# A change to a kernel

A Trainium2 kernel in Tile. Each change is traced through the code before it is run; then its result is given, and at the end why.

## The inputs

From the reference program:

~~~python
D_MODEL = 1024
BATCH = 1
SEQ = 1024
DEPTH = 1
CHUNK = 64
Q_BLOCK = 128
D_MIX = D_MODEL
DIFF_HEADS = 4
DIFF_QK_DIM = 64
DIFF_V_DIM = 2 * DIFF_QK_DIM
DIFF_WIDTH = DIFF_HEADS * DIFF_V_DIM
MLA_HEADS = 4
MLA_Q_RANK = 256
MLA_KV_RANK = 128
MLA_NOPE_DIM = 128
MLA_ROPE_DIM = 64
MLA_QK_DIM = MLA_NOPE_DIM + MLA_ROPE_DIM
MLA_V_DIM = 128
MLA_WIDTH = MLA_HEADS * MLA_V_DIM
ROPE_THETA = 10000.0
REL_BUCKETS = 32
REL_MAX_DIST = 128
RMS_EPS = 1e-6
NEG_INF = -1e30
COL_DIFF_Q = DIFF_HEADS * 2 * DIFF_QK_DIM
COL_DIFF_K = DIFF_HEADS * 2 * DIFF_QK_DIM
COL_DIFF_V = DIFF_WIDTH
COL_MLA_CQ = MLA_Q_RANK
COL_MLA_CKV = MLA_KV_RANK
COL_MLA_KR = MLA_ROPE_DIM
COL_GATE = D_MIX
IN_COLS = COL_DIFF_Q + COL_DIFF_K + COL_DIFF_V + COL_MLA_CQ + COL_MLA_CKV + COL_MLA_KR + COL_GATE
kernel_name = "hybrid_diffattn_mla_parallel_heads"
_drawn_inputs = setup_inputs
def setup_inputs(seed: int = 0) -> dict:
    key = jax.random.key(seed)
    ks = jax.random.split(key, 24)
    f32 = jnp.float32
    nrm = lambda k, shape, s: jax.random.normal(k, shape, f32) * s
    gain = lambda k, shape: 1.0 + 0.1 * jax.random.normal(k, shape, f32)
    x = jax.random.normal(ks[0], (BATCH, SEQ, D_MODEL), f32)
    c = jax.random.normal(ks[1], (BATCH, D_MODEL), f32)
    offset = jax.random.randint(ks[2], (BATCH, 1), 0, 1024, dtype=jnp.int32) * CHUNK
    positions = (offset + jnp.arange(SEQ, dtype=jnp.int32)[None, :]).astype(jnp.int32)
    return {
        "x": x,
        "c": c,
        "positions": positions,
        "rel_bias": nrm(ks[3], (REL_BUCKETS, DIFF_HEADS), 0.5),
        "ada_w": nrm(ks[4], (DEPTH, D_MODEL, 3 * D_MODEL), 0.5 * D_MODEL ** -0.5),
        "ada_b": nrm(ks[5], (DEPTH, 3 * D_MODEL), 0.02),
        "norm_g": gain(ks[6], (DEPTH, D_MODEL)),
        "w_in": nrm(ks[7], (DEPTH, D_MODEL, IN_COLS), D_MODEL ** -0.5),
        "diff_q_norm": gain(ks[8], (DEPTH, DIFF_QK_DIM)),
        "diff_k_norm": gain(ks[9], (DEPTH, DIFF_QK_DIM)),
        "diff_lambda": nrm(ks[10], (DEPTH, 4, DIFF_QK_DIM), 0.1),
        "diff_sub_norm": gain(ks[11], (DEPTH, DIFF_V_DIM)),
        "mla_q_a_norm": gain(ks[12], (DEPTH, MLA_Q_RANK)),
        "mla_kv_a_norm": gain(ks[13], (DEPTH, MLA_KV_RANK)),
        "w_uq": nrm(ks[14], (DEPTH, MLA_Q_RANK, MLA_HEADS * MLA_QK_DIM), MLA_Q_RANK ** -0.5),
        "w_uk": nrm(ks[15], (DEPTH, MLA_KV_RANK, MLA_HEADS * MLA_NOPE_DIM), MLA_KV_RANK ** -0.5),
        "w_uv": nrm(ks[16], (DEPTH, MLA_KV_RANK, MLA_HEADS * MLA_V_DIM), MLA_KV_RANK ** -0.5),
        "mla_q_norm": gain(ks[17], (DEPTH, MLA_QK_DIM)),
        "mla_k_norm": gain(ks[18], (DEPTH, MLA_QK_DIM)),
        "w_out": nrm(ks[19], (DEPTH, D_MIX, D_MODEL), D_MIX ** -0.5),
    }
def setup_inputs(seed=0):
    import zlib
    import numpy as np
    out = dict(_drawn_inputs(seed))
    spreads = {}
    factors = {'rel_bias': 3.541,
     'ada_b': 5.018,
     'norm_g': 4.028,
     'diff_q_norm': 8.0,
     'diff_k_norm': 8.0,
     'diff_lambda': 8.0,
     'diff_sub_norm': 4.566,
     'mla_q_a_norm': 8.0,
     'mla_kv_a_norm': 8.0,
     'w_uq': 4.119,
     'w_uk': 4.461,
     'mla_q_norm': 8.0,
     'mla_k_norm': 8.0}
    for name, (base, spread) in spreads.items():
        noise = np.random.default_rng([zlib.crc32(name.encode()), seed]).standard_normal(out[name].shape)
        drawn = base * np.exp(spread * noise) if base else spread * noise
        out[name] = __import__('jax').numpy.asarray(drawn.astype(out[name].dtype))
    for name, factor in factors.items():
        out[name] = (out[name] * factor).astype(out[name].dtype)
    return out
~~~

## The kernel

This version passes the check below. Parts that the changes do not touch are left out, as marked.

~~~python
import math
from contextlib import ExitStack
import concourse.bass as bass
import concourse.tile as tile
from concourse import mybir
from concourse.masks import make_identity
F32 = mybir.dt.float32
F32R = mybir.dt.float32r
I32 = mybir.dt.int32
AF = mybir.ActivationFunctionType
ALU = mybir.AluOpType
AX = mybir.AxisListType
PSUM = bass.MemoryType.PSUM
DRAM = bass.MemoryType.DRAM
P = 128
S = 1024
D = 1024
NT = S // P
KT = D // P
EPS = 1e-6
BIG = 1e30
MAGIC = 12582912.0
THRESH = (1, 2, 3, 4, 5, 6, 7, 8, 12, 16, 23, 32, 46, 64, 91)
LAM_INIT = 0.8 - 0.6 * math.exp(-0.3 * 0)
CQ, CKV, KR = 256, 128, 64
COL_DQ, COL_DK, COL_DV, COL_MLA, COL_G = 0, 512, 1024, 1536, 1984
INV_2PI_LIMBS = 6
W1 = 7
BANKS = {"a": 4, "b": 3, "t": 1}
class Fused:
    def __init__(self, ctx, tc, ins, out, general, tagname, flag=None):
        self.flag = flag
        self.ctx, self.tc, self.nc = ctx, tc, tc.nc
        self.i, self.out = ins, out
        self.general = general
        self.pre = tagname
    def pool(self, ctx, name, bufs=1, **kw):
        return ctx.enter_context(self.tc.tile_pool(name=self.pre + name, bufs=bufs, **kw))
    def mm3(self, out, wh, wl, xh, xl, start, stop):
        t = self.nc.tensor
        t.matmul(out, wh, xh, start=start, stop=False)
        t.matmul(out, wh, xl, start=False, stop=False)
        t.matmul(out, wl, xh, start=False, stop=stop)
    def rstd(self, out, ss, scale, pool):
        a, v = self.nc.scalar.activation, self.nc.vector
        n = out.shape[1]
        x = pool.tile([P, 8], F32, name="rsx", tag="rsv", bufs=4)[:, :n]
        t = pool.tile([P, 8], F32, name="rst", tag="rstt", bufs=4)[:, :n]
        v.tensor_scalar(x, ss, scale, EPS, op0=ALU.mult, op1=ALU.add)
        a(t, x, AF.Ln)
        a(t, t, AF.Exp, scale=-0.5)
        v.scalar_tensor_tensor(x, x, -0.5, t, op0=ALU.mult, op1=ALU.mult)
        v.tensor_tensor(x, x, t, op=ALU.mult)
        v.scalar_tensor_tensor(out, x, 1.5, t, op0=ALU.add, op1=ALU.mult)
    def act_tables(self):
        self.tc.keep_in_program_order(self.nc.scalar.preload_act_table_set("natural_log_exp_and_others"))
    def constants(self):
        nc, i = self.nc, self.i
        c = self.c = self.pool(self.ctx, "const")
        self.eps_t = c.tile([P, 1], F32, name="eps_t")
        nc.vector.memset(self.eps_t, EPS)
        self.ones = c.tile([P, P], F32, name="ones")
        nc.vector.memset(self.ones, 1.0)
        self.ident = c.tile([P, P], F32, name="ident")
        make_identity(nc, self.ident)
        self.ident_r = c.tile([P, P], F32R, name="ident_r")
        nc.vector.tensor_copy(self.ident_r, self.ident)
        d = nc.gpsimd.dma_start
        self.c_col = c.tile([P, KT], F32, name="c_col")
        nc.sync.dma_start(self.c_col, i["c"].rearrange("o (k p) -> p (o k)", p=P))
        self.ng = c.tile([P, KT], F32, name="ng")
        d(self.ng, i["norm_g"].rearrange("o (k p) -> p (o k)", p=P))
        self.adab = c.tile([P, 16], F32, name="adab")
        d(self.adab, i["ada_b"][0:1, 0:2048].rearrange("o (k p) -> p (o k)", p=P))
    def constants_late(self, c, tp):
        nc, i = self.nc, self.i
        v = nc.vector
        d = nc.sync.dma_start
        self.mqa = c.tile([P, 2], F32, name="mqa")
        self.mkva = c.tile([P, 1], F32, name="mkva")
        self.gsub = c.tile([P, 1], F32, name="gsub")
        self.gd = c.tile([P, 64], F32, name="gd")
        self.gm = c.tile([P, 64], F32, name="gm")
        self.gmc = c.tile([P, 1], F32, name="gmc")
        self.nlam = c.tile([P, 1], F32, name="nlam")
        raw = tp("craw")
        gd, gm, gmc, dl = raw[:, 0:64], raw[:, 64:128], raw[:, 128:129], raw[:, 256:512]
        col = lambda x: x.rearrange("o (k p) -> p (o k)", p=P)
        d(self.mkva, col(i["mla_kv_a_norm"]))
        d(self.mqa, col(i["mla_q_a_norm"]))
        d(self.gd, i["diff_q_norm"].to_broadcast([P, 64]))
        d(gd, i["diff_k_norm"].to_broadcast([P, 64]))
        d(self.gm, i["mla_q_norm"][:, P:].to_broadcast([P, 64]))
        d(gm, i["mla_k_norm"][:, P:].to_broadcast([P, 64]))
        d(self.gmc, col(i["mla_q_norm"][:, 0:P]))
        d(gmc, col(i["mla_k_norm"][:, 0:P]))
        d(self.gsub, col(i["diff_sub_norm"]))
        d(dl, i["diff_lambda"].rearrange("o f n -> o (f n)").to_broadcast([P, 256]))
        yield
        for g, other, n in ((self.gd, gd, 64), (self.gm, gm, 192), (self.gmc, gmc, 192)):
            v.scalar_tensor_tensor(g, g, -(float(n) ** -0.5), other, op0=ALU.mult, op1=ALU.mult)
        v.tensor_scalar(self.gsub, self.gsub, 1.0 - LAM_INIT, None, op0=ALU.mult)
        dl = dl.rearrange("p (a b n) -> p a b n", a=2, b=2)
        pr = raw[:, 512:640].rearrange("p (a n) -> p a n", a=2)
        ls = raw[:, 640:642]
        v.tensor_tensor(pr, dl[:, :, 0, :], dl[:, :, 1, :], op=ALU.mult)
        v.tensor_reduce(ls, pr, axis=AX.X, op=ALU.add)
        nc.scalar.activation(ls, ls, AF.Exp)
        v.tensor_tensor(self.nlam, ls[:, 1:2], ls[:, 0:1], op=ALU.subtract)
        v.tensor_scalar(self.nlam, self.nlam, -LAM_INIT, None, op0=ALU.add)
    def rope_tables(self, c, tp):
        nc, i = self.nc, self.i
        v = nc.vector
        self.cc = c.tile([P, NT, 64], F32, name="cc")
        self.sc = c.tile([P, NT, 64], F32, name="sc")
# ... lines 116 to 121 left out
        quarters = [q for n in range(3 if self.general else 2) for t in [tp(f"rope{n}")] for q in range(0, D, 256) for q in [t[:, q : q + 256]]]
        buf = lambda nm: quarters.pop().rearrange("p (t n) -> p t n", t=NT)
        ang = buf("ang")
        v.tensor_tensor(
# ... lines 126 to 130 left out
        def reduce_turns(t):
            v.tensor_scalar(n, t, MAGIC, None, op0=ALU.add)
            v.tensor_scalar(n, n, -MAGIC, None, op0=ALU.add)
            v.tensor_tensor(t, t, n, op=ALU.subtract)
# ... lines 135 to 173 left out
        hpi = c.tile([P, 1], F32, name="hpi")
        v.memset(hpi, math.pi / 2)
        sh = buf("sh")
        ch = buf("ch")
        nc.scalar.activation(sh, ang, AF.Sin, scale=0.5)
        nc.scalar.activation(ch, ab, AF.Sin, scale=-0.5, bias=hpi)
        s2 = n
        v.tensor_tensor(s2, sh, sh, op=ALU.mult)
        for h in range(2):
            v.tensor_scalar(self.cc[:, :, h * 32 : h * 32 + 32], s2, -2.0, 1.0, op0=ALU.mult, op1=ALU.add)
            stt(self.sc[:, :, h * 32 : h * 32 + 32], sh, -2.0 if h == 0 else 2.0, ch, op0=ALU.mult, op1=ALU.mult)
    def prologue(self):
        nc, i, c = self.nc, self.i, self.c
# ... lines 187 to 191 left out
        self.dk_d, self.dq_d = (spill.tile([8, P, S], F32, name=f"d{n}_d") for n in "kq")
        self.mkp_d, self.mqp_d = (spill.tile([4, P, S], F32, name=f"mp{n}_d") for n in "kq")
        self.mk_d, self.mq_d = (spill.tile([4, P, S], F32, name=f"m{n}_d") for n in "kq")
        self.dv_d, self.mv_d = (spill.tile([4, P, NT, P], F32, name=f"{n}v_d") for n in "dm")
        hp = self.pool(self.hctx, "h")
        xp = self.pool(xctx, "x", side="right")
        self.hTh = hp.tile([P, KT, S], F32R, name="hTh")
        xT = [[hp.tile([P, 512], F32, name="xTk", tag="hl", bufs=2 * KT) for _ in range(KT)] for _ in range(2)]
        self.hTl = [[], []]
        self.wctx = ExitStack()
        self.wp = self.pool(self.wctx, "w")
        self.act_tables()
        sc = self.silu_c = c.tile([P, KT], F32, name="silu_c")
        e = c.tile([P, KT], F32, name="e_c")
        a.activation(e, self.c_col, AF.Exp, scale=-1.0)
        v.tensor_scalar(e, e, 1.0, None, op0=ALU.add)
        v.reciprocal(e, e)
        v.tensor_tensor(sc, e, self.c_col, op=ALU.mult)
        ada = i["ada_w"][0].rearrange("(k p) n -> p k n", p=P)[:, :, 0 : 2 * D].rearrange("p k (h n) -> p k h n", h=2)
        x = i["x"][0].rearrange("(t p) n -> p t n", p=P)
        xs, adas = [], []
        unit = [], [], 448
        def load_x(s):
            xt = xp.tile([P, D], F32, name="xt", tag="xt", bufs=NT)
            nc.sync.dma_start(xt, x[:, s, :])
            xs.append(xt)
        def load_ada(k):
            t = xp.tile([P, KT, 2, P], F32, name="ada", tag="ada", bufs=3)
            for h in range(2):
                js = slice(4 * h, 4 * h + 4)
                for g in range(2):
                    nc.sync.dma_start(t[:, js, g, :], ada[:, js, g, k * P : k * P + P])
            adas.append(t)
        self.pctx = ExitStack()
        pt = self.pt = self.pool(self.pctx, "ps0", space=PSUM)
        ss = c.tile([P, NT], F32, name="ssx")
        rs = c.tile([P, NT], F32, name="rsx")
        self.ab = c.tile([P, KT, 2], F32, name="ab_mod")
        def gemv(k):
            ad = adas[k]
            g = xp.tile([P, 2, P], F32, name="gemv", tag="gemv", bufs=2)
            v.tensor_scalar(g, ad[:, 0], sc[:, 0:1], None, op0=ALU.mult)
            for j in range(1, KT):
                v.scalar_tensor_tensor(g, ad[:, j], sc[:, j : j + 1], g, op0=ALU.mult, op1=ALU.add)
            return g
        def modulation(k, g):
            m = pt.tile([P, 512], F32, name="mod", tag="t", bufs=1)
            for h in range(2):
                nc.tensor.matmul(m[:, h : h + 1], g[:, h, :], self.ones[:, 0:1], start=True, stop=True)
            ab = self.ab[:, k, :]
            v.tensor_scalar(ab[:, 0:1], m[:, 1:2], self.adab[:, KT + k : KT + k + 1], 1.0, op0=ALU.add, op1=ALU.add)
            v.tensor_tensor(ab[:, 0:1], ab[:, 0:1], self.ng[:, k : k + 1], op=ALU.mult)
            v.tensor_tensor(ab[:, 1:2], m[:, 0:1], self.adab[:, k : k + 1], op=ALU.add)
        def normed(b):
            for s in range(4 * b, 4 * b + 4):
                junk = xp.tile([P, D], F32, name="junk", tag="junk", bufs=1)
                a.activation(junk, xs[s], AF.Square, accum_out=ss[:, s : s + 1])
                self.rstd(rs[:, s : s + 1], ss[:, s : s + 1], 1.0 / D, c)
                nc.gpsimd.tensor_scalar(xs[s], xs[s], rs[:, s : s + 1], 0.0, op0=ALU.mult, op1=ALU.add)
        def transposed(b, ks, tags):
            ts = [pt.tile([P, 512], F32, name="xT", tag=t, bufs=BANKS[t]) for _, t in zip(ks, tags)]
            for j in range(4):
                for k, t in zip(ks, ts):
                    nc.tensor.transpose(t[:, j * P : j * P + P], xs[4 * b + j][:, k * P : k * P + P], self.ident)
            for k, t in zip(ks, ts):
                if k % 2 == 0:
                    a.copy(xT[b][k], t)
                else:
                    v.tensor_copy(xT[b][k], t)
        def modulated(b, k):
            h32 = xp.tile([P, 512], F32, name="h32", tag="h32", bufs=3)
            sl = slice(512 * b, 512 * b + 512)
            a.activation(h32, xT[b][k], AF.Identity, bias=self.ab[:, k, 1:2], scale=self.ab[:, k, 0:1])
            a.copy(self.hTh[:, k, sl], h32)
            self.hTl[b].append(hp.tile([P, 512], F32R, name="hTl", tag="hl", bufs=2 * KT))
            nc.gpsimd.tensor_tensor(self.hTl[b][k], h32, self.hTh[:, k, sl].bitcast(F32), op=ALU.subtract)
        acc = {}
        def step(k, tokens, after_hi=None):
            n = unit[2]
            hi, lo = unit[0][k], unit[1][k]
            for s in tokens:
                if k == 0:
                    tag = "a" if s < 4 else "b"
                    acc[s] = pt.tile([P, 512], F32, name="u1", tag=tag, bufs=BANKS[tag])
                x = self.hTh[:, k, s * P : s * P + P]
                nc.tensor.matmul(acc[s][:, :n], x, hi, start=k == 0, stop=False)
                nc.tensor.matmul(acc[s][:, :n], x, lo, start=False, stop=False)
            if after_hi is not None:
                after_hi()
            for s in tokens:
                x = self.hTl[s // 4][k][:, (s % 4) * P : (s % 4) * P + P]
                nc.tensor.matmul(acc[s][:, :n], x, hi, start=False, stop=k == KT - 1)
        load_w = lambda k: self.load_rows(unit, COL_MLA, k, pool=True)
        for s in range(4):
            load_x(s)
# ... lines 287 to 293 left out
        spare = lambda nm: xp.tile([P, D], F32, name=nm, tag="xt", bufs=NT)
        late = [self.constants_late(c, spare), self.rope_tables(c, spare)]
        with self.tc.manual_schedule(engines={mybir.EngineType.PE, mybir.EngineType.DVE}):
            g = gemv(0)
            transposed(0, range(KT), "aaaabbbt")
            modulation(0, g)
            g = gemv(1)
            modulated(0, 0)
            step(0, range(4))
            modulation(1, g)
            modulated(0, 1)
            load_ada(2)
            load_w(2)
            step(1, range(4))
            for k in range(KT):
                transposed(1, [k], "b")
                if k < 2:
                    modulated(1, k)
                if k == 1:
                    g = gemv(2)
            modulation(2, g)
            step(0, range(4, W1))
            step(1, range(4, W1))
            load_ada(3)
            load_w(3)
            g = gemv(3)
            for k in range(2, KT):
                if k + 2 < KT:
                    load_ada(k + 2)
                    load_w(k + 2)
                modulated(0, k)
                modulated(1, k)
                if k + 1 < KT:
                    step(k, range(W1), lambda: modulation(k + 1, g))
                else:
                    step(k, range(W1))
                if k + 2 < KT:
                    g = gemv(k + 2)
        for g in late:
            next(g)
        for g in late:
            next(g, None)
        self.act_tables()
# ... lines 337 to 339 left out
        self.lat = {}
        for s in range(W1):
            self.mla_latent(acc[s], s)
        for s in range(W1, NT):
            t = self.bank("t", "u1b")
            for k in range(KT):
                self.unit_mm(t, s, k, unit)
            self.mla_latent(t, s)
    def bank(self, tag, name):
        return self.pt.tile([P, 512], F32, name=name, tag=tag, bufs=BANKS[tag])
    def load_rows(self, unit, col, k, pool=None):
# ... lines 351 to 353 left out
        raw = self.wp.tile([P, 512], F32, name="wraw", tag="wraw", bufs=3)[:, :n]
        nc.sync.dma_start(raw, w[:, k, col : col + n])
        bufs = 10 if self.general else 12
        h = self.wp.tile([P, 512], F32R, name="wh", tag="wh", bufs=bufs)[:, :n]
        l = self.wp.tile([P, 512], F32R, name="wl", tag="wl", bufs=bufs)[:, :n]
        nc.scalar.copy(h, raw)
        (nc.gpsimd if k % 2 or pool else nc.vector).tensor_tensor(l, raw, h.bitcast(F32), op=ALU.subtract)
        hi.append(h)
        lo.append(l)
    def load_unit(self, col, n):
        unit = [], [], n
        for k in range(KT):
            self.load_rows(unit, col, k)
        return unit
    def unit_mm(self, acc, s, k, unit):
        hi, lo, n = unit
        sl = slice(s * P, s * P + P)
        self.mm3(acc[:, :n], self.hTh[:, k, sl], self.hTl[s // 4][k][:, (s % 4) * P : (s % 4) * P + P], hi[k][:, :n], lo[k][:, :n], k == 0, k == KT - 1)
    def evac_qk(self, ps, s, dst, gain):
        nc, v, tmp = self.nc, self.nc.vector, self.tmp
        sq = tmp.tile([P, 512], F32, name="sq", tag="sq", bufs=2)
        nc.scalar.activation(sq, ps, AF.Square)
        ss = tmp.tile([P, 8], F32, name="ss", tag="ss", bufs=2)
        v.tensor_reduce(ss, sq.rearrange("p (g n) -> p g n", g=8), axis=AX.X, op=ALU.add)
        r = tmp.tile([P, 8], F32, name="r", tag="r", bufs=2)
        self.rstd(r, ss, 1.0 / 64, tmp)
        x = tmp.tile([P, 8, 64], F32, name="xn", tag="xn", bufs=2)
        v.tensor_tensor(x, ps.rearrange("p (g n) -> p g n", g=8), r.unsqueeze(2).to_broadcast([P, 8, 64]), op=ALU.mult)
        if gain:
            nc.gpsimd.tensor_tensor(x, x, self.gd.unsqueeze(1).to_broadcast([P, 8, 64]), op=ALU.mult)
        xx = tmp.tile([P, 8, 2, 64], F32R, name="xx", tag="xx", bufs=2)
        nc.scalar.copy(xx[:, :, 0], x)
        v.tensor_tensor(xx[:, :, 1], x, xx[:, :, 0].bitcast(F32), op=ALU.subtract)
        def transpose():
            for b in range(2):
                t = self.pt.tile([P, 4, P], F32R, name="kt", tag="b", bufs=3)
                for j in range(4):
                    nc.tensor.transpose(t[:, j, :], xx[:, 4 * b + j].rearrange("p x n -> p (x n)"), self.ident_r)
                self.spill(dst, 4 * b, s, t, a=b == 0)
        return transpose
    def spill(self, dst, h0, s, t, a=True, scale=None):
        nc = self.nc
        st = self.tmp.tile([P, 4, P], F32, name="st", tag="st", bufs=5)
        src = t.bitcast(F32)
        if scale is not None:
            nc.scalar.activation(st, src, AF.Identity, scale=scale)
        elif a:
            nc.scalar.copy(st, src)
        else:
            nc.vector.tensor_copy(st, src)
        nc.sync.dma_start(dst[h0 : h0 + 4].rearrange("h p t -> p h t")[:, :, s * P : s * P + P], st)
    def evac_v(self, t, s, dst, a):
        st = self.tmp.tile([P, 512], F32, name="vst", tag="vst", bufs=2)
        if a:
            self.nc.scalar.copy(st, t)
        else:
            self.nc.vector.tensor_copy(st, t)
        self.nc.sync.dma_start(dst.rearrange("h p s n -> p h s n")[:, :, s, :], st.rearrange("p (h n) -> p h n", h=4))
    def mla_latent(self, t, s):
        nc, v, a, tmp = self.nc, self.nc.vector, self.nc.scalar, self.tmp
        sq = tmp.tile([P, 512], F32, name="sq", tag="sq", bufs=2)
        ss = tmp.tile([P, 8], F32, name="ss", tag="ss", bufs=2)
        r = tmp.tile([P, 8], F32, name="r", tag="r", bufs=2)
        a.activation(sq[:, 0:CQ], t[:, 0:CQ], AF.Square, accum_out=ss[:, 0:1])
        a.activation(sq[:, CQ:384], t[:, CQ:384], AF.Square, accum_out=ss[:, 1:2])
        v.tensor_scalar(ss[:, 0:1], ss[:, 0:1], CKV / CQ, None, op0=ALU.mult)
        self.rstd(r[:, 0:2], ss[:, 0:2], 1.0 / CKV, tmp)
        lat = tmp.tile([P, 448], F32, name="lat", tag="lat", bufs=NT)
        v.tensor_scalar(lat[:, 0:CQ], t[:, 0:CQ], r[:, 0:1], None, op0=ALU.mult)
# ... lines 423 to 425 left out
    def mla_weights(self):
        nc, v, a, i, tmp = self.nc, self.nc.vector, self.nc.scalar, self.i, self.tmp
        def load(src, n, g, nm):
            raw = tmp.tile([P, 768], F32, name="upraw", tag="upraw", bufs=1)
            nc.sync.dma_start(raw[:, :n], src)
            hi = tmp.tile([P, n], F32R, name=f"{nm}h")
            lo = tmp.tile([P, n], F32R, name=f"{nm}l")
            a.activation(hi, raw[:, :n], AF.Identity, scale=g)
            v.scalar_tensor_tensor(lo, raw[:, :n], g, hi.bitcast(F32), op0=ALU.mult, op1=ALU.subtract)
            return hi, lo
# ... lines 436 to 439 left out
    def rope(self, out, src, nh, s):
        g = self.nc.gpsimd
        t = self.tmp.tile([P, 4, 64], F32, name="rt", tag="rt", bufs=1)[:, :nh, :]
        bc = lambda x: x.unsqueeze(1).to_broadcast([P, nh, x.shape[-1]])
        g.tensor_tensor(t[:, :, 0:32], src[:, :, 32:64], bc(self.sc[:, s, 0:32]), op=ALU.mult)
        g.tensor_tensor(t[:, :, 32:64], src[:, :, 0:32], bc(self.sc[:, s, 32:64]), op=ALU.mult)
        g.tensor_tensor(out, src, bc(self.cc[:, s, :]), op=ALU.mult)
        g.tensor_tensor(out, out, t, op=ALU.add)
    def split(self, hi, lo, src):
        g = self.nc.gpsimd
        g.tensor_scalar(hi, src, 1.0, 0.0, op0=ALU.mult, op1=ALU.add)
        g.tensor_tensor(lo, src, hi.bitcast(F32), op=ALU.subtract)
    def mla_tile(self, s):
        nc, v, a, tmp, pt = self.nc, self.nc.vector, self.nc.scalar, self.tmp, self.pt
        lat = self.lat.pop(s)
        kpe = tmp.tile([P, 1, 64], F32, name="kpe", tag="kpe", bufs=1)
        self.rope(kpe, lat[:, 384:448].unsqueeze(1), 1, s)
        kps = tmp.tile([P, 1], F32, name="kps", tag="kps", bufs=2)
        sq = tmp.tile([P, 512], F32, name="sq", tag="sq", bufs=2)
        a.activation(sq[:, 0:64], kpe[:, 0, :], AF.Square, accum_out=kps)
        nc.gpsimd.tensor_tensor(kpe[:, 0, :], kpe[:, 0, :], self.gm, op=ALU.mult)
        t = pt.tile([P, 3, P], F32, name="ct", tag="b", bufs=3)
        for j in range(3):
            nc.tensor.transpose(t[:, j, :], lat[:, j * P : j * P + P], self.ident)
        ch = tmp.tile([P, 3, P], F32R, name="ch", tag="ch", bufs=1)
        cl = tmp.tile([P, 3, P], F32R, name="cl", tag="cl", bufs=1)
# ... lines 466 to 468 left out
        kn = pt.tile([P, 4, P], F32, name="kn", tag="b", bufs=3)
        self.mm3(kn.rearrange("p h n -> p (h n)"), ch[:, 2], cl[:, 2], *self.wk, True, True)
        ksq = tmp.tile([P, 4, P], F32, name="ksq", tag="sq", bufs=2)
        a.activation(ksq, kn, AF.Square)
        kss = tmp.tile([P, 4], F32, name="kss", tag="kss", bufs=2)
        v.tensor_reduce(kss, ksq, axis=AX.X, op=ALU.add)
        v.tensor_scalar(kss, kss, kps[:, 0:1], None, op0=ALU.add)
        kr = tmp.tile([P, 4], F32, name="krs", tag="krs", bufs=2)
        self.rstd(kr, kss, 1.0 / 192, tmp)
        kf = tmp.tile([P, 4, P], F32, name="kf", tag="kf", bufs=1)
        v.tensor_tensor(kf, kn, kr.unsqueeze(2).to_broadcast([P, 4, P]), op=ALU.mult)
        kp = tmp.tile([P, 4, 64], F32, name="kp", tag="kp", bufs=1)
# ... lines 481 to 483 left out
        kk = tmp.tile([P, 4, 2, 64], F32R, name="kk", tag="kk", bufs=1)
        self.split(kk[:, :, 0], kk[:, :, 1], kp)
        vv = pt.tile([P, 512], F32, name="vv", tag="b", bufs=3)
        self.mm3(vv, ch[:, 2], cl[:, 2], *self.wv, True, True)
        self.evac_v(vv, s, self.mv_d, True)
        qn = tmp.tile([P, 4, P], F32, name="qn", tag="qn", bufs=1)
        qp = tmp.tile([P, 4, 64], F32, name="qp", tag="qp", bufs=1)
        for b in range(2):
            qq = pt.tile([P, 2, 192], F32, name="qu", tag="b", bufs=3)
# ... lines 493 to 496 left out
            qsq = tmp.tile([P, 2, 192], F32, name="qsq", tag="sq", bufs=2)
            a.activation(qsq, qq, AF.Square)
            qss = tmp.tile([P, 2], F32, name="qss", tag="qss", bufs=2)
            v.tensor_reduce(qss, qsq, axis=AX.X, op=ALU.add)
            qr = tmp.tile([P, 2], F32, name="qrs", tag="qrs", bufs=2)
# ... lines 502 to 505 left out
        qe = tmp.tile([P, 4, 64], F32, name="qe", tag="qe", bufs=1)
        self.rope(qe, qp, 4, s)
        qk = tmp.tile([P, 4, 2, 64], F32R, name="qk", tag="qk", bufs=1)
        self.split(qk[:, :, 0], qk[:, :, 1], qe)
        yield
        for dst, src, gain in ((self.mk_d, kf, self.gmc[:, 0:1]), (self.mq_d, qn, None)):
            t = pt.tile([P, 4, P], F32, name="kqt", tag="b", bufs=3)
# ... lines 513 to 516 left out
        for dst, src in ((self.mkp_d, kk), (self.mqp_d, qk)):
            t = pt.tile([P, 4, P], F32R, name="kqp", tag="b", bufs=3)
# ... lines 519 to 521 left out
    def projections(self):
# ... lines 523 to 525 left out
        tiles = [self.mla_tile(s) for s in range(NT)]
# ... lines 527 to 534 left out
        late = []
        def token_unit(unit, evac):
            for s in range(NT):
                t = pt.tile([P, 512], F32, name="u", tag="a", bufs=4)
                for k in range(KT):
                    self.unit_mm(t, s, k, unit)
                late.append(evac(t, s))
                if len(late) > 1:
                    fn = late.pop(0)
                    if fn is not None:
                        fn()
                for step in mla.pop(0):
                    next(step, None)
# ... lines 548 to 554 left out
        for g in range(2):
            hi, lo, _ = self.load_unit(COL_G + 512 * g, 512)
            if g == 0:
# ... lines 558 to 560 left out
                if self.flag is not None:
                    position_flag(nc, self.i, self.flag, self.dp, pt.tile([P, 512], F32, name="pf", tag="t", bufs=1), self.ones)
            for h in range(4):
                sg = self.sgp.tile([P, S], F32, name=f"sg{4 * g + h}")
                self.sg.append(sg)
                hs = slice(h * P, h * P + P)
                for q in range(2):
                    t = pt.tile([P, 512], F32, name="u", tag="a", bufs=4)
# ... lines 569 to 576 left out
    def output_gate(self):
        nc, v, i, dp = self.nc, self.nc.vector, self.i, self.dp
        ada = i["ada_w"][0].rearrange("(k p) n -> p k n", p=P)
        g = self.gate = dp.tile([P, D], F32, name="gate")
        v.memset(g, 0.0)
        nc.gpsimd.dma_start(g[0:1, :], i["ada_b"][0:1, 2048:3072])
        for k in range(KT):
            t = dp.tile([P, D], F32, name="adag", tag="raw", bufs=2)
            nc.sync.dma_start(t, ada[:, k, 2048:3072])
            v.scalar_tensor_tensor(g, t, self.silu_c[:, k : k + 1], g, op0=ALU.mult, op1=ALU.add)
        for q in range(2):
            t = self.pt.tile([P, 512], F32, name="gps", tag="t", bufs=1)
            nc.tensor.matmul(t, self.ones, g[:, q * 512 : q * 512 + 512], start=True, stop=True)
            v.tensor_copy(self.gate[:, q * 512 : q * 512 + 512], t)
    def attention_setup(self):
# ... lines 592 to 595 left out
        mf = dp.tile([P, 256], F32, name="mf", tag="bt", bufs=2)
        v.memset(mf, 0.0)
        v.memset(mf[0:64, 192:256], BIG)
        self.mask = dp.tile([P, 256], F32R, name="mask")
        v.tensor_copy(self.mask, mf)
        rb = dp.tile([32, P], F32, name="rb")
        v.memset(rb, 0.0)
        nc.gpsimd.dma_start(rb[:, 0:4], i["rel_bias"])
        oh = dp.tile([32, 512], F32, name="oh", tag="raw", bufs=2)
        nc.gpsimd.dma_start(oh, i["cst"][0:32, 0:512])
        self.J = dp.tile([P, P], F32, name="J")
        nc.gpsimd.dma_start(self.J, i["cst"][:, 512:640])
        t = self.pt.tile([P, 512], F32, name="bv", tag="t", bufs=1)
        nc.tensor.matmul(t, rb, oh, start=True, stop=True)
        vec = dp.tile([4, 512], F32, name="vec", tag="raw", bufs=2)
        v.tensor_copy(vec, t[0:4, :])
        self.vec_d = self.pool(self.rctx, "dram", space=DRAM).tile([4, 512], F32, name="vec_d")
        nc.gpsimd.dma_start(self.vec_d, vec)
    def head_bias(self, h, ps):
        nc, v, dp = self.nc, self.nc.vector, self.dp
        rev = dp.tile([P, 256], F32, name="rev", tag="bt", bufs=2)
# ... lines 617 to 621 left out
        b = dp.tile([P, 256], F32, name="b", tag="bt", bufs=2)
        v.tensor_copy(b, t[:, 0:256])
        v.memset(b[0:64, 192:256], BIG)
        bh = dp.tile([P, 256], F32R, name="bh", tag="bh", bufs=1)
        bl = dp.tile([P, 256], F32R, name="bl", tag="bl", bufs=1)
        self.split(bh, bl, b)
        return [bh, bl]
    def load_split(self, src, hi, lo):
        raw = self.dp.tile([P, S], F32, name="raw", tag="raw", bufs=2)
        self.nc.sync.dma_start(raw, src)
        self.nc.scalar.copy(hi, raw)
        self.nc.gpsimd.tensor_tensor(lo, raw, hi.bitcast(F32), op=ALU.subtract)
    def load_v(self, pool, tag, src):
        vh, vl = (pool.tile([P, NT, P], F32R, name=f"v{x}", tag=tag, bufs=2) for x in "hl")
        flat = lambda t: t.rearrange("p s n -> p (s n)")
        self.load_split(flat(src), flat(vh), flat(vl))
        return vh, vl
    def diff_operands(self, h, ps=None):
# ... lines 640 to 643 left out
        for half in range(2):
            q = dp.tile([P, 2, 2, 512], F32R, name=f"dq{half}", tag="dq", bufs=2)
# ... lines 646 to 648 left out
            if half == 0:
                for c in range(2):
                    kT.append(dp.tile([P, S], F32R, name=f"dk{c}", tag="dk", bufs=2))
                    d(kT[c], self.dk_d[2 * h + c])
                vh, vl = self.load_v(dp, "dv", self.dv_d[h])
        if ps is None:
            ps = lambda: self.pt.tile([P, 512], F32, name="bt", tag="t", bufs=1)
        return kT, qT, vh, vl, None if self.general else self.head_bias(h, ps)
    def mla_operands(self, h):
        ap = self.ap
        d = self.nc.gpsimd.dma_start
        kh, kl, kp = (ap.tile([P, S], F32R, name=f"mk{x}", tag="mk", bufs=3) for x in "hlp")
        q = ap.tile([P, 2, S], F32R, name="mq", tag="mq", bufs=2)
        qp = ap.tile([P, 2, S], F32R, name="mqp", tag="mq", bufs=2)
# ... lines 663 to 670 left out
    def scores(self, passes, extra, gtile, p, mx, sm):
# ... lines 672 to 680 left out
        for c0, n in chunks:
            lg = self.ps.tile([P, 512], F32, name="lg", tag="lg", bufs=3)
# ... lines 683 to 698 left out
        nc.scalar.activation(p, p, AF.Exp, bias=mx, scale=-1.0, accum_out=sm)
    def ptile(self, c, pr, klen):
        if self.general:
            t = self.ap.tile([P, S], F32, name=f"p{c}", tag=f"p{c}", bufs=2 - c)
        else:
            k = pr if c == 0 else 2 + pr % 2
            t = self.ap.tile([P, (pr + 1) * 256], F32, name=f"p{c}", tag=f"p{c}_{k}", bufs=2)
        return t[:, :klen]
    def general_tile(self, row, i):
        if not self.general:
            return None
        t = self.ap.tile([P, S], F32, name="gt", tag="gt", bufs=1)
        self.nc.sync.dma_start(t, self.gen_d[row, i])
        return t
    def transpose_probs(self, pr, ptiles):
# ... lines 714 to 716 left out
        for b in range(nkb // 2):
            t = self.ps.tile([P, 512], F32, name="pt", tag="pt", bufs=2)
# ... lines 719 to 724 left out
            else:
                order = [(2 * b, 0), (2 * b, 1), (2 * b + 1, 0), (2 * b + 1, 1)]
                h = self.ap.tile([P, 512], F32R, name="pTh", tag="pTh", bufs=3)
                l = self.ap.tile([P, 512], F32R, name="pTl", tag="pTl", bufs=3)
# ... lines 729 to 737 left out
    def av(self, pT, vh, vl):
        acc = self.ps.tile([P, 512], F32, name="acc", tag="acc", bufs=2)
        n = len(pT)
        for j in range(n):
            ph, pl = pT[j]
            self.mm3(acc[:, 0:256], vh[:, j, :], vl[:, j, :], ph, pl, j == 0, j == n - 1)
        return acc[:, 0:256]
    def diff_probs(self, opnd, h, pr):
        nc, v, ap = self.nc, self.nc.vector, self.ap
        kT, qT, _, _, bias = opnd
        ptiles = []
        for j in range(2):
            i = 2 * pr + j
            klen = S if self.general else (i + 1) * P
            mx = ap.tile([P, 2], F32, name="mx", tag="mx", bufs=6)
            sm = ap.tile([P, 2], F32, name="sm", tag="sm", bufs=6)
# ... lines 754 to 766 left out
    def diff_out(self, opnd, h, pr, ptiles):
        pT = self.transpose_probs(pr, ptiles)
        acc = self.av(pT, opnd[2], opnd[3])
        o = self.ap.tile([P, 256], F32, name="o", tag="o", bufs=2)
        self.nc.scalar.copy(o, acc)
        sq = self.ap.tile([P, 256], F32, name="sqd", tag="sqd", bufs=2)
        self.nc.scalar.activation(sq, o, AF.Square)
        return lambda: self.diff_norm(h, pr, o, sq)
    def diff_norm(self, h, pr, o, sq):
        nc, v, a, ap, ps = self.nc, self.nc.vector, self.nc.scalar, self.ap, self.ps
        sl = slice(pr * 256, pr * 256 + 256)
        ms = ps.tile([P, 512], F32, name="ms", tag="m", bufs=1)
        nc.tensor.matmul(ms[:, 0:256], self.ones, sq, start=True, stop=True)
        a.activation(sq, ms[:, 0:256], AF.Ln, bias=self.eps_t, scale=1.0 / P)
        a.activation(sq, sq, AF.Exp, scale=-0.5)
        v.scalar_tensor_tensor(o, o, self.gsub[:, 0:1], sq, op0=ALU.mult, op1=ALU.mult)
        nc.gpsimd.tensor_tensor(self.sg[h][:, sl], o, self.sg[h][:, sl], op=ALU.mult)
    def mla_probs(self, opnd, h, pr):
# ... lines 785 to 787 left out
        for j in range(2):
            i = 2 * pr + j
            klen = S if self.general else (i + 1) * P
            mx = ap.tile([P, 2], F32, name="mx", tag="mx", bufs=6)
            sm = ap.tile([P, 2], F32, name="sm", tag="sm", bufs=6)
# ... lines 793 to 801 left out
    def mla_out(self, opnd, h, pr, ptiles):
        pT = self.transpose_probs(pr, ptiles)
        acc = self.av(pT, opnd[5], opnd[6])
        sl = slice(pr * 256, pr * 256 + 256)
        self.nc.vector.tensor_tensor(self.sg[4 + h][:, sl], acc, self.sg[4 + h][:, sl], op=ALU.mult)
    def attention(self):
# ... lines 808 to 812 left out
        zf = ap.tile([P, P], F32, name="zf", tag="o", bufs=2)
        v.memset(zf, 0.0)
        self.last = tuple(ap.tile([P, 512], F32R, name=f"last{x}") for x in "hl")
        for t in self.last:
            v.tensor_copy(t[:, 0:P], zf)
        bias_ps = lambda: self.ps.tile([P, 512], F32, name="bt", tag="m", bufs=1)
# ... lines 819 to 827 left out
        for n in range(len(steps) + ahead):
# ... lines 829 to 835 left out
            if n >= ahead:
# ... lines 837 to 840 left out
                if last and (k, h) == ("d", 1):
                    for j in self.order[:3]:
                        self.load_wout(j, *[wop.tile([P, D], F32R, name=f"wo{x}{j}") for x in "hl"])
                if last and (k, h) == ("d", 3):
                    for j, tag in zip(self.order[:4], ("dk", "dv", "dq", "dq")):
                        if tag == "dq":
                            t = self.dp.tile([P, 2, D], F32R, name=f"mix{j}", tag=tag, bufs=2)
                            self.mixed[j] = t[:, 0], t[:, 1]
                        else:
                            self.mixed[j] = tuple(self.dp.tile([P, D], F32R, name=f"mix{x}{j}", tag=tag, bufs=2) for x in "hl")
# ... lines 851 to 858 left out
    def load_wout(self, j, hi, lo):
        self.load_split(self.i["w_out"][0][j * P : j * P + P, :], hi, lo)
        self.wo[j] = hi, lo
    def output(self):
# ... lines 863 to 869 left out
        for n, j in enumerate(self.order):
            if j not in wo:
                self.load_wout(j, *[op.tile([P, D], F32R, name=f"wo{x}{j}") for x in "hl"])
            if j not in mixed:
                mixed[j] = tuple(op.tile([P, S], F32R, name=f"mix{x}{j}") for x in "hl")
                a.copy(mixed[j][0], self.sg[j])
                v.tensor_tensor(mixed[j][1], self.sg[j], mixed[j][0].bitcast(F32), op=ALU.subtract)
        def load_x(s):
            xt = op.tile([P, D], F32, name="xr", tag="xr", bufs=2)
            nc.sync.dma_start(xt, x[:, s, :])
            return xt
        def mm(acc, s, q, n):
            oh, ol = mixed[self.order[n]]
            wh, wl = wo[self.order[n]]
            sl = slice(s * P, s * P + P)
            cs = slice(q * 512, q * 512 + 512)
            self.mm3(acc, oh[:, sl], ol[:, sl], wh[:, cs], wl[:, cs], n == 0, n == 7)
        accs = {}
        for n in range(8):
            for s in (6, 7, 4, 5):
                for q in range(2):
                    if n == 0:
                        accs[s, q] = ps.tile([P, 512], F32, name="o", tag="o", bufs=8)
                    mm(accs[s, q], s, q, n)
        def finish(acc, s, q, xt):
            sl = slice(q * 512, q * 512 + 512)
            t = op.tile([P, 512], F32, name="yt", tag="yt", bufs=4)
            v.tensor_tensor(t, acc, self.gate[:, sl], op=ALU.mult)
            v.tensor_tensor(t, t, xt[:, sl], op=ALU.add)
            nc.sync.dma_start(y[:, s, sl], t)
# ... lines 900 to 903 left out
        for s in range(4):
            x1 = load_x(s)
            for q in range(2):
                acc = ps.tile([P, 512], F32, name="o", tag="o", bufs=8)
# ... lines 908 to 912 left out
    def general_tiles(self):
# ... lines 914 to 916 left out
        self.gen_d = dp.tile([5, NT, P, S], F32, name="gen_d")
        with ExitStack() as ctx:
            tp = self.pool(ctx, "gen")
            pos = i["positions"]
            ki = tp.tile([P, S], I32, name="ki")
            nc.sync.dma_start(ki, pos.to_broadcast([P, S]))
            qi = tp.tile([P, NT], I32, name="qi")
            nc.sync.dma_start(qi, pos.rearrange("o (t p) -> p (o t)", p=P))
            rb = tp.tile([P, P], F32, name="rb")
            nc.sync.dma_start(rb, i["rel_bias"].rearrange("b h -> (b h)").unsqueeze(0).to_broadcast([P, P]))
            def limbs(src, shape, nm):
                out = []
                for j, (sh, msk) in enumerate(((12, None), (None, 4095), (6, 63))):
                    t = tp.tile(shape, I32, name=f"{nm}t", tag=f"{nm}t")
# ... lines 931 to 936 left out
                    f = tp.tile(shape, F32, name=f"{nm}{j}")
# ... lines 938 to 942 left out
            for t in range(NT):
                dh = tp.tile([P, S], F32, name="dh", tag="dh", bufs=2)
                rel = tp.tile([P, S], F32, name="rel", tag="rel", bufs=2)
                v.tensor_scalar(dh, kh, qh[:, t : t + 1], None, op0=ALU.subtract)
                v.tensor_scalar(rel, kc, qc[:, t : t + 1], None, op0=ALU.subtract)
                mask = tp.tile([P, S], F32, name="mask", tag="mask", bufs=2)
# ... lines 949 to 953 left out
                n = tp.tile([P, S], F32, name="n", tag="n", bufs=2)
                v.scalar_tensor_tensor(n, rel, -1.0, rel, op0=ALU.mult, op1=ALU.max)
                bk = tp.tile([P, S], F32, name="bk", tag="bk", bufs=2)
# ... lines 957 to 959 left out
                for h in range(4):
                    b = tp.tile([P, S], F32, name="b", tag="b", bufs=2)
                    for k in range(32):
                        if k == 16:
                            continue
                        one = tp.tile([P, S], F32, name="one", tag="one", bufs=2)
# ... lines 966 to 971 left out
    def run(self):
        self.constants()
        if self.general:
            self.general_tiles()
        self.prologue()
        self.projections()
        self.attention()
        self.output()
def position_flag(nc, ins, flag, tp, ps, ones):
    v = nc.vector
    posi = tp.tile([P, NT], I32, name="posi")
    nc.gpsimd.dma_start(posi, ins["positions"].rearrange("o (t p) -> p (o t)", p=P))
    p0i = tp.tile([P, 1], I32, name="p0i")
    nc.gpsimd.dma_start(p0i, ins["positions"][0:1, 0:1].to_broadcast([P, 1]))
    pos = tp.tile([P, NT], F32, name="posn")
    p0 = tp.tile([P, 1], F32, name="p0")
    v.tensor_copy(pos, posi)
    v.tensor_copy(p0, p0i)
    ii = tp.tile([P, NT], I32, name="ii")
    nc.gpsimd.iota(ii, pattern=[[P, NT]], base=0, channel_multiplier=1)
    fi = tp.tile([P, NT], F32, name="fi")
    v.tensor_copy(fi, ii)
    bad = tp.tile([P, NT + 3], F32, name="bad")
# ... lines 995 to 998 left out
    q = tp.tile([P, 1], F32, name="q64")
    r = tp.tile([P, 1], F32, name="r64")
# ... lines 1001 to 1004 left out
    tot = tp.tile([P, 1], F32, name="totf")
    v.tensor_reduce(tot, bad, axis=AX.X, op=ALU.add)
    nc.tensor.matmul(ps[:, 0:1], ones, tot, start=True, stop=True)
    f = tp.tile([1, 1], F32, name="ff")
    v.tensor_scalar(f, ps[0:1, 0:1], 0.0, None, op0=ALU.is_gt)
    v.tensor_copy(flag, f)
def hybrid_layer(tc, ins, out, mode="both"):
    with ExitStack() as ctx:
        nc = tc.nc
        flag = ctx.enter_context(tc.tile_pool(name="flag", bufs=1)).tile([1, 1], I32, name="flag") if mode == "both" else None
# ... lines 1015 to 1025 left out
_INS = [
# ... lines 1027 to 1029 left out
def _constants():
    import numpy as np
    cst = np.zeros((P, 704), np.float32)
    for j in range(511):
        rel = j - 255
        n = abs(rel)
        b = sum(n >= t for t in THRESH) + (16 if rel > 0 else 0)
        cst[b, j] -= 1.0
        cst[15, j] += 1.0
    cst[np.arange(P), 512 + P - 1 - np.arange(P)] = 1.0
    cst[:, 640:672] = (10000.0 ** (-np.arange(32) / 32.0)).astype(np.float32)
    return cst
def kernel(**inputs):
# ... lines 1043 to 1047 left out
    for name in _INS:
        a = _np.ascontiguousarray(inputs[name])
        arrays[f"in_{name}_dram"] = a
        args[name] = nc.dram_tensor(f"in_{name}_dram", a.shape, mybir.dt.from_np(a.dtype), kind="ExternalInput").ap()
    a = _constants()
    arrays["in_cst_dram"] = a
    args["cst"] = nc.dram_tensor("in_cst_dram", a.shape, F32, kind="ExternalInput").ap()
    out = nc.dram_tensor("out_0_dram", (1, S, D), F32, kind="ExternalOutput").ap()
# ... lines 1056 to 1060 left out
~~~

## The check

Each version is built for the chip and then run in the instruction-level simulator with its race detector on. The run must end, and the outputs must be finite and agree with the reference within bounds. A version can fail by a data race, a semaphore race, a deadlock, NaN or inf, wrong values, a read of memory that it has not written, or a refusal by the build. The simulator fills memory that was never written with NaN and refuses most reads of bytes that still belong to an earlier tile. Tile gives a tile its slot at its first write; tiles of one tag take their slots in the order in which the code first writes them, while other ready work may be reordered; a deadlock over slots is found when the kernel is built.

## Change 1, to the kernel above

~~~diff
--- before.py
+++ after.py
@@ -46,11 +46,14 @@
         n = out.shape[1]
         x = pool.tile([P, 8], F32, name="rsx", tag="rsv", bufs=4)[:, :n]
         t = pool.tile([P, 8], F32, name="rst", tag="rstt", bufs=4)[:, :n]
-        v.tensor_scalar(x, ss, scale, EPS, op0=ALU.mult, op1=ALU.add)
-        a(t, x, AF.Ln)
+        a(t, ss, AF.Ln, bias=self.eps_t, scale=scale)
         a(t, t, AF.Exp, scale=-0.5)
-        v.scalar_tensor_tensor(x, x, -0.5, t, op0=ALU.mult, op1=ALU.mult)
-        v.tensor_tensor(x, x, t, op=ALU.mult)
+        v.tensor_scalar(x, ss, -0.5 * scale, -0.5 * EPS, op0=ALU.mult, op1=ALU.add)
+        if n == 1:
+            v.scalar_tensor_tensor(x, t, x, t, op0=ALU.mult, op1=ALU.mult)
+        else:
+            v.tensor_tensor(x, x, t, op=ALU.mult)
+            v.tensor_tensor(x, x, t, op=ALU.mult)
         v.scalar_tensor_tensor(out, x, 1.5, t, op0=ALU.add, op1=ALU.mult)
     def act_tables(self):
         self.tc.keep_in_program_order(self.nc.scalar.preload_act_table_set("natural_log_exp_and_others"))
@@ -227,14 +230,18 @@
         ss = c.tile([P, NT], F32, name="ssx")
         rs = c.tile([P, NT], F32, name="rsx")
         self.ab = c.tile([P, KT, 2], F32, name="ab_mod")
-        def gemv(k):
+        gs = {}
+        def gemv(k, js=range(KT)):
             ad = adas[k]
-            g = xp.tile([P, 2, P], F32, name="gemv", tag="gemv", bufs=2)
-            v.tensor_scalar(g, ad[:, 0], sc[:, 0:1], None, op0=ALU.mult)
-            for j in range(1, KT):
-                v.scalar_tensor_tensor(g, ad[:, j], sc[:, j : j + 1], g, op0=ALU.mult, op1=ALU.add)
-            return g
-        def modulation(k, g):
+            for j in js:
+                if j == 0:
+                    g = gs[k] = xp.tile([P, 2, P], F32, name="gemv", tag="gemv", bufs=2)
+                    v.tensor_scalar(g, ad[:, 0], sc[:, 0:1], None, op0=ALU.mult)
+                else:
+                    g = gs[k]
+                    v.scalar_tensor_tensor(g, ad[:, j], sc[:, j : j + 1], g, op0=ALU.mult, op1=ALU.add)
+        def modulation(k):
+            g = gs.pop(k)
             m = pt.tile([P, 512], F32, name="mod", tag="t", bufs=1)
             for h in range(2):
                 nc.tensor.matmul(m[:, h : h + 1], g[:, h, :], self.ones[:, 0:1], start=True, stop=True)
@@ -253,11 +260,12 @@
             for j in range(4):
                 for k, t in zip(ks, ts):
                     nc.tensor.transpose(t[:, j * P : j * P + P], xs[4 * b + j][:, k * P : k * P + P], self.ident)
-            for k, t in zip(ks, ts):
-                if k % 2 == 0:
-                    a.copy(xT[b][k], t)
-                else:
-                    v.tensor_copy(xT[b][k], t)
+            return ts
+        def copied(b, k, t):
+            if k % 2 == 0 or k == KT - 1:
+                a.copy(xT[b][k], t)
+            else:
+                v.tensor_copy(xT[b][k], t)
         def modulated(b, k):
             h32 = xp.tile([P, 512], F32, name="h32", tag="h32", bufs=3)
             sl = slice(512 * b, 512 * b + 512)
@@ -294,46 +302,51 @@
         spare = lambda nm: xp.tile([P, D], F32, name=nm, tag="xt", bufs=NT)
         late = [self.constants_late(c, spare), self.rope_tables(c, spare)]
         with self.tc.manual_schedule(engines={mybir.EngineType.PE, mybir.EngineType.DVE}):
-            g = gemv(0)
-            transposed(0, range(KT), "aaaabbbt")
-            modulation(0, g)
-            g = gemv(1)
+            gemv(0)
+            banks = transposed(0, range(KT), "aaaabbbt")
+            copied(0, KT - 1, banks[-1])
+            copied(0, 0, banks[0])
+            gemv(1, range(3))
+            modulation(0)
             modulated(0, 0)
+            gemv(1, range(3, KT))
+            for k in range(1, KT - 1):
+                copied(0, k, banks[k])
             step(0, range(4))
-            modulation(1, g)
+            modulation(1)
             modulated(0, 1)
             load_ada(2)
             load_w(2)
             step(1, range(4))
             for k in range(KT):
-                transposed(1, [k], "b")
+                copied(1, k, transposed(1, [k], "b")[0])
                 if k < 2:
                     modulated(1, k)
-                if k == 1:
-                    g = gemv(2)
-            modulation(2, g)
+                gemv(2, [k])
             step(0, range(4, W1))
-            step(1, range(4, W1))
+            modulation(2)
             load_ada(3)
             load_w(3)
-            g = gemv(3)
+            gemv(3)
+            step(1, range(4, W1))
+            modulation(3)
             for k in range(2, KT):
                 if k + 2 < KT:
                     load_ada(k + 2)
                     load_w(k + 2)
+                    gemv(k + 2)
                 modulated(0, k)
                 modulated(1, k)
-                if k + 1 < KT:
-                    step(k, range(W1), lambda: modulation(k + 1, g))
-                else:
-                    step(k, range(W1))
+                step(k, range(W1))
                 if k + 2 < KT:
-                    g = gemv(k + 2)
-        for g in late:
-            next(g)
-        for g in late:
-            next(g, None)
-        self.act_tables()
+                    modulation(k + 2)
+                if k == KT - 3:
+                    for g in late:
+                        next(g)
+                if k == KT - 2:
+                    for g in late:
+                        next(g, None)
+                    self.act_tables()
         xctx.close()
         self.tctx = ExitStack()
         self.tmp = self.pool(self.tctx, "tmp", side="right")
~~~

### Trace

1. Hunks in order.
 - `rstd`: Ln is taken directly from `ss` with `bias=self.eps_t`. `x` becomes minus half the scaled sum. For `n == 1` a single `scalar_tensor_tensor` uses `x` as pointer scalar. Tags `rsv` and `rstt` keep bufs=4.
 - `gemv`/`modulation`: the accumulator goes into the dict `gs`, and `gemv` takes a range of `j`. Tag `gemv` keeps bufs=2, tag `t` bufs=1.
 - `transposed` returns its banks. `copied` evacuates one, and k=7 moves from DVE to ACT.
 - Manual block: copies, `gemv` pieces and modulations are reordered. The `late` generators and the second `act_tables` move inside the loop at k=5 and k=6.

2. `rstd` algebra. The old x was u = scale*ss + EPS, then -0.5*u*t*t, then (x+1.5)*t. The new t is exp(-0.5*Ln(scale*ss+eps)), the same quantity, since ACTIVATE computes func(scale*in+bias). The new x = ss*(-0.5*scale) + (-0.5*EPS) = -0.5*u. For n > 1 two multiplies by t give -0.5*u*t². For n == 1, `v.scalar_tensor_tensor(x, t, x, t, ...)` gives (t*x)*t, also the same. The last line is unchanged, so the Newton step keeps its value up to rounding.

3. Is the n == 1 operand legal? `x` is `[:, :1]` of a [P,8] tile, so it is [P,1], which a pointer scalar must be. Inputs `t`, `t` and the scalar all start at partition 0 in SBUF, so no pair starts in different quadrants. Does overwriting x while it is the scalar harm? There is one element per partition, and the only write of x needs that partition's x first. The Trainium skill's VectorE page says a same-engine read of a fresh [P,1] scalar is stale without a semaphore; here x is a tile written one instruction earlier, and Tile tracks that read-after-write and emits the wait.

4. Who writes `eps_t`? `nc.vector.memset(self.eps_t, EPS)` in `constants`, and `run` calls `constants` before `prologue`. It has its own name in a bufs=1 pool entered on `self.ctx`, and `diff_norm` reads it much later, so it is live for every call. `ss` is now read twice, by ACT and DVE, both before `out` is written. Even if a hidden caller aliased `out` with `ss`, the `out` write comes last.

5. `gemv` slots (2). g0 takes one, `gemv(1, range(3))` the second. `modulation(0)` reads g0 by matmul and pops it. `gemv(1, range(3, KT))` finds `gs[1]`. `modulation(1)` releases g1. `gemv(2, [0])` starts g2, with j=1..7 over the eight trips, so all eight terms are added. `modulation(2)`, `gemv(3)`, `modulation(3)` follow. Loop k=2: `gemv(4)`, `step(2)`, `modulation(4)`; k=5: `gemv(7)`, `modulation(7)`; k=6 and 7: none. At most two are live, and each key is written before its pop.

6. Does each `modulated(·, k)` follow `modulation(k)`? k=0: yes. k=1: yes, and `modulated(1,1)` is later still. k=2, k=3: both modulations stand before the loop. k=4 is modulated on trip 4 and produced at the end of trip 2; k=7 is produced at the end of trip 5. No column of `ab_mod` is read unwritten.

7. `ada` slots (3). The calls for 0 and 1 lie in left-out lines 287-293; `adas[0]` and `adas[1]` are indexed just as before. `load_ada(2)` takes the third. `load_ada(3)` reuses slot 0, finished by `gemv(0)`. `load_ada(4)` needs gemv(1) done, `load_ada(5)` needs gemv(2), which ended at the k=7 transpose trip, and `load_ada(7)` needs gemv(4), issued on trip 2. Every release is earlier in DVE order than the `gemv` that waits on the load, so this ring closes.

8. PSUM tag `t`, one bank. `transposed(0, ...)` puts k=7 there. `copied(0, 7, banks[-1])` on ACT stands before `modulation(0)`, whose matmul then gets the bank. Nothing that this copy needs comes from DVE work behind `modulation(0)`: its destination is a fresh `hl` slot. Later `m` tiles are each released by the DVE reads inside the same `modulation`, before the next one.

9. Tags `a` (4) and `b` (3). Banks k=0..3 hold `a`, k=4..6 hold `b`. Copies 0..6 all precede `step(0, range(4))`, which takes the four `a` banks. In the second half `transposed(1, [k], "b")[0]` rotates three banks with its copy immediately after; acc 4..6 take `b` after all eight. PE waits only on copies placed earlier on ACT or DVE. Total is still 8 banks.

10. Could the new first-write order on `hl` (16 slots) deadlock? Order: xT0[7], xT0[0], hTl0[0], xT0[1..6], hTl0[1], xT1[0], hTl1[0], xT1[1], hTl1[1], xT1[2..7]. After that four hTl tiles plus six xT0 and six xT1 are live, exactly 16, because xT0[0], xT0[1], xT1[0], xT1[1] are free after their `h32` reads. Next, hTl0[2] follows the `h32` read that frees xT0[2]; each `modulated` call thereafter frees one and takes one. Does xT0[7], first written and long lived, matter? Only if slots rotated strictly; in the old order xT1[6] was the 19th writer while the third slot's xT0[2] was still live, so the slots must come from a free pool, as Tile allocates them.

11. Does hTl0[0] ahead of xT0[1] make a cycle with DVE's fixed order? hTl0[0] needs ACT and GpSimd work and `ab[:, 0]`, whose DVE writes in `modulation(0)` precede the DVE copy of xT0[1]. It needs no later DVE or PE instruction. Likewise xT1[0] behind hTl0[1] needs `modulation(1)`, already placed after `step(0)`, which itself needs only earlier things.

12. `late` inside the loop. On k=5 the first halves run, on k=6 the second, then `act_tables` once. `spare` draws from `xt` with 8 slots; all `xs` readers ended with the k=7 transpose of block 1. Craw plus two or three rope tiles fit. `for g in late` shadows nothing now, since `gemv` and `modulation` own their `g` locally. The DMAs are behind the last `load_ada(7)`. Parts of `rope_tables` are left out; its printed DVE and ACT work depends on its own tiles and constants, not on step 7.

13. Activation tables: Sin ends before the second preload in program order, and what follows on trip 7 is Identity and copy. The Trainium skill's ScalarE page says cheap functions such as copy and identity are in every set. The Exp of `constants_late` still precedes rope's Sin. Later Ln/Exp in `mla_latent` come after the preload as before. Whether the builder treats `keep_in_program_order` specially inside the block is not shown; ACT is not among the manual engines.

14. `step` order per accumulator: k=0 with `start`, then 1, 2..7 with `stop` at 7. For tokens 4..6 `step(0)` and `step(1)` are merely separated by `modulation(2)`, whose matmuls write bank `t`, not theirs, so the written-bits of their accumulation groups stand.

15. Weighing: no fault was found in values, slots, banks or order. The riskiest new access is the 16-slot `hl` ring with xT0[7] first, closed by the `h32` activation of `modulated` that frees a tile before each new `hTl`. Next is the in-place pointer scalar, closed by its [P,1] shape. What remains is the hidden rope code under manual DVE order. The forecast is that the version passes.

Verdict before the run: it passes the check (chance of passing: 87 in 100).

### Result

The version passed the check.

## Why change 1 passed

A near version deadlocked:

~~~text
DeadlockException: Deadlock detected!
Tile mod_302 (needed by I-303, InstMatmult from kernel.py::247) is waiting for a slot of tag 't' of pool 'f_ps0' (bufs=1); all of that tag's slots are held by xT_264.
Tile ada_495 (needed by I-496, InstDMACopy from kernel.py::226) is waiting for a slot of tag 'ada' (without tag= or offset=, a tile's tag is its name) of pool 'f_x' (bufs=3); all of that tag's slots are held by ada_147, ada_352, ada_460.
[cut]
~~~

From that version to this one:

~~~diff
--- before.py
+++ after.py
@@ -263,5 +263,5 @@
             return ts
         def copied(b, k, t):
-            if k % 2 == 0:
+            if k % 2 == 0 or k == KT - 1:
                 a.copy(xT[b][k], t)
             else:
@@ -305,4 +305,5 @@
             gemv(0)
             banks = transposed(0, range(KT), "aaaabbbt")
+            copied(0, KT - 1, banks[-1])
             copied(0, 0, banks[0])
             gemv(1, range(3))
@@ -310,5 +311,5 @@
             modulated(0, 0)
             gemv(1, range(3, KT))
-            for k in range(1, KT):
+            for k in range(1, KT - 1):
                 copied(0, k, banks[k])
             step(0, range(4))
~~~

The tightest place is PSUM tag `t`, which has one slot (`BANKS["t"]` is 1). `transposed(0, range(KT), "aaaabbbt")` gives it to k=7, and `modulation(0)` then asks for the same tag. The near version copied k=7 on DVE as the last trip of `range(1, KT)`, behind `modulation(0)`. DVE and PE run in written order under `manual_schedule`, so DVE stopped at the `tensor_scalar` that reads `m`. The matmul that writes `m` waited for the slot, and the slot waited for the DVE copy.

The message names this: `mod_302` waits on tag `t`, held by `xT_264`. The stalled `ada_495` is likely a consequence, since `gemv` pieces queue behind the blocked DVE work.

In this version `copied(0, KT - 1, banks[-1])` stands before `modulation(0)`, and `k == KT - 1` puts it on ACT. The bank is therefore released by work that needs no later DVE instruction. The old kernel was protected because `transposed` itself made every copy before `modulation(0, g)`. The deciding rule, one slot released only after its reader and engines held in written order, comes from the code and the message. The build found the cycle, so nothing reached a chip.

The trace in hindsight. The forecast was right. Step 8 decided it: it put the k=7 copy before `modulation(0)` and checked that the copy needs no DVE work behind that call. The recount of step 10 holds: 20 first writes by the last `xT1` copy, 4 + 6 + 6 = 16 live, and `xT1[6]` the 19th writer in the old order. Step 15 ranked the `hl` ring as riskiest, while the near run shows tag `t` was the narrow place. Steps 12 and 13 rested on left-out lines of `rope_tables`, including where its yield falls before Sin, and step 7 on lines 287-293. The pass settles those doubts for the simulator only.

To carry over. When evacuations are split from the transposes under a manual schedule, check for each one-slot PSUM tag that the copy freeing it is not queued, on a fixed-order engine, behind an instruction that needs the tag's next tile.
